# A change to a kernel

A Trainium2 kernel in Tile. Each change is traced through the code before it is run; then its result is given, and at the end why.

## The inputs

From the reference program:

~~~python
D_MODEL = 2048
BATCH = 1
SEQ = 256
DEPTH = 2
HEAD_DIM = 128
MIX_WIDTH = D_MODEL
A_HEADS = 4
A_NOPE = 128
A_ROPE = 64
A_V = 128
Q_LORA_RANK = 448
KV_LORA_RANK = 512
B_HEADS = 6
B_KV_HEADS = 2
B_GROUP = B_HEADS // B_KV_HEADS
GRID_W = 64
C_HEADS = 6
C_BRANCHES = ((128, 1), (512, 4), (2048, 16))
D_FF = 4 * D_MODEL
ROPE_THETA = 10000.0
Q_BLOCK = 128
EPS = 1e-6
NEG_INF = -1e30
IN_SIZES = (Q_LORA_RANK, KV_LORA_RANK, A_ROPE,
            B_HEADS * HEAD_DIM, B_KV_HEADS * HEAD_DIM, B_KV_HEADS * HEAD_DIM,
            C_HEADS * HEAD_DIM, C_HEADS * HEAD_DIM, C_HEADS * HEAD_DIM)
IN_WIDTH = sum(IN_SIZES)
OUT_SIZES = (A_HEADS * A_V, B_HEADS * HEAD_DIM, C_HEADS * HEAD_DIM)
kernel_name = "hymba_style_mla_gqa2d_dilated_encoder"
_drawn_inputs = setup_inputs
def setup_inputs(seed: int = 0) -> dict:
    key = jax.random.key(seed)
    ks = jax.random.split(key, 16)
    f32 = jnp.float32
    def nrm(k, shape, scale):
        return jax.random.normal(k, shape, f32) * scale
    def gain(k, shape):
        return 1.0 + 0.02 * jax.random.normal(k, shape, f32)
    return {
        "x": jax.random.normal(ks[0], (BATCH, SEQ, D_MODEL), f32),
        "ln1_g": gain(ks[1], (DEPTH, D_MODEL)),
        "w_in": nrm(ks[2], (DEPTH, D_MODEL, IN_WIDTH), D_MODEL ** -0.5),
        "g_q_a": gain(ks[3], (DEPTH, Q_LORA_RANK)),
        "w_uq": nrm(ks[4], (DEPTH, Q_LORA_RANK, A_HEADS * (A_NOPE + A_ROPE)), Q_LORA_RANK ** -0.5),
        "g_kv_a": gain(ks[5], (DEPTH, KV_LORA_RANK)),
        "w_ukv": nrm(ks[6], (DEPTH, KV_LORA_RANK, A_HEADS * (A_NOPE + A_V)), KV_LORA_RANK ** -0.5),
        "g_qn_b": gain(ks[7], (DEPTH, HEAD_DIM)),
        "g_kn_b": gain(ks[8], (DEPTH, HEAD_DIM)),
        "g_out": gain(ks[9], (DEPTH, MIX_WIDTH)),
        "w_out": nrm(ks[10], (DEPTH, MIX_WIDTH, D_MODEL), MIX_WIDTH ** -0.5),
        "ln2_g": gain(ks[11], (DEPTH, D_MODEL)),
        "w_ff1": nrm(ks[12], (DEPTH, D_MODEL, D_FF), D_MODEL ** -0.5),
        "w_ff2": nrm(ks[13], (DEPTH, D_FF, D_MODEL), D_FF ** -0.5),
        "ln_f_g": gain(ks[14], (D_MODEL,)),
    }
def setup_inputs(seed=0):
    import zlib
    import numpy as np
    out = dict(_drawn_inputs(seed))
    spreads = {}
    factors = {'g_q_a': 8.0,
     'g_kv_a': 4.593,
     'g_qn_b': 6.376,
     'g_kn_b': 6.73,
     'g_out': 2.99,
     'ln2_g': 3.117,
     'ln_f_g': 2.822}
    for name, (base, spread) in spreads.items():
        noise = np.random.default_rng([zlib.crc32(name.encode()), seed]).standard_normal(out[name].shape)
        drawn = base * np.exp(spread * noise) if base else spread * noise
        out[name] = __import__('jax').numpy.asarray(drawn.astype(out[name].dtype))
    for name, factor in factors.items():
        out[name] = (out[name] * factor).astype(out[name].dtype)
    return out
~~~

## The kernel

This version passes the check below. Parts that the changes do not touch are left out, as marked.

~~~python
import math
from collections import defaultdict
from contextlib import ExitStack
import concourse.bass as bass
import concourse.tile as tile
from concourse import mybir
from concourse.masks import make_identity
from concourse._compat import with_exitstack
F32 = mybir.dt.float32
F32R = mybir.dt.float32r
AF = mybir.ActivationFunctionType
ALU = mybir.AluOpType
AX = mybir.AxisListType
PSUM = bass.MemoryType.PSUM
P = 128
T = 256
D = 2048
KT = 16
DEPTH = 2
EPS = 1e-6
NG = 58
HL_BUFS = 5
RAW_BUFS = 3
WARM = 12
def split_chunks(n):
    return [n] if n <= 1024 else [n // 2, n // 2]
GROUP = {"s": 0, "a": 0, "b": 0, "u": 1, "v": 0, "c": 0, "o": 2, "p": 2, "w": 2, "f": 3, "g": 4}
NGROUP = 5
# ... lines 29 to 39 left out
    cols = {"ur": 1024, "o": 1280, "w": 1536}
    return [(n, cols.get(n, cols.get(n[0], 2048))) for n in names]
UNITS = layer_units()
POS = {n: i for i, (n, _) in enumerate(UNITS)}
# ... lines 44 to 53 left out
):
# ... lines 55 to 57 left out
    const = ctx.enter_context(tc.tile_pool(name="const", bufs=1))
    sb = ctx.enter_context(tc.tile_pool(name="sb", bufs=1))
    ps = ctx.enter_context(tc.tile_pool(name="ps", bufs=1, space=PSUM))
    uid = [0]
    def nm(s):
        uid[0] += 1
        return f"{s}_{uid[0]}"
    def ring(dt=F32):
        return sb.tile([P, 512], dt, tag="ring", name=nm("ring"), bufs=24)
    def hxt():
        return sb.tile([P, 512], F32R, tag="hx", name=nm("hx"), bufs=16)
    def t1k():
        return sb.tile([P, T], F32, tag="t", name=nm("t"), bufs=9)
    def z2():
        return sb.tile([P, 512], F32, tag="z2", name=nm("z2"), bufs=4)
    def stat(n):
        return sb.tile([P, n], F32, tag=f"st{n}", name=nm("st"), bufs=8)
    def accbank():
        return ps.tile([P, 512], F32, tag="acc", name=nm("acc"), bufs=4)
    def attbank():
        return ps.tile([P, 512], F32, tag="att", name=nm("att"), bufs=3)
# ... lines 79 to 97 left out
    def load_part(u, c0, c1):
        g, o, n = unit_src[u]
        if c0 == 0:
            raw_t[u] = sb.tile([P, 2048], F32, tag="raw", name=nm("raw"), bufs=RAW_BUFS)
        src = ws[g][o:o + P * n].rearrange("(p n) -> p n", n=n)
        sp.dma_start(out=raw_t[u][:, c0:c1], in_=src[:, c0:c1])
    def load_to(u):
        while loaded[0] < min(u, len(units)):
            load_part(loaded[0], 0, unit_src[loaded[0]][2])
            loaded[0] += 1
    def split_to(c):
        while splitted[0] < min(c, len(chunks)):
# ... lines 110 to 113 left out
            hi = sb.tile([P, 1024], F32R, tag="hi", name=nm("hi"), bufs=HL_BUFS)
            lo = sb.tile([P, 1024], F32R, tag="lo", name=nm("lo"), bufs=HL_BUFS)
# ... lines 116 to 121 left out
    ones = const.tile([P, P], F32, name="ones")
    pool.memset(ones, 1.0)
    small = ps.tile([P, 512], F32, name="small")
    for _ in range(WARM):
        pe.matmul(small[:, :P], ones, ones, start=True, stop=True)
    g_sb = const.tile([P, 2 * NG + 16], F32, name="g_sb")
    act.dma_start(out=g_sb, in_=gains)
    xt = [const.tile([P, 2 * T], F32, name=f"xt{g}") for g in range(8)]
    for g in range(8):
# ... lines 131 to 136 left out
    ident = const.tile([P, P], F32, name="ident")
    make_identity(nc, ident)
    nhalf = const.tile([P, 16], F32, name="nhalf")
    pool.memset(nhalf, -0.5)
    def xs(m):
        return xt[m // 2][:, (m % 2) * T:(m % 2 + 1) * T]
    def gcol(l, base, k):
        c = l * NG + base + k
        return g_sb[:, c:c + 1]
    G_LN1, G_LN2, G_OUT, G_QA, G_KVA, G_QN, G_KN = 0, 16, 32, 48, 52, 56, 57
    def scaled_split(dst, src, g):
        act.activation(out=dst[:, :T], in_=src, func=AF.Copy, scale=g)
        dve.scalar_tensor_tensor(out=dst[:, T:], in0=src, scalar=g, in1=dst[:, :T].bitcast(F32),
                                 op0=ALU.mult, op1=ALU.subtract)
    def new_acc():
        return sb.tile([P, T], F32, tag="sacc", name=nm("sacc"), bufs=3)
    def add_sq(acc, src, first, n=P):
        if first:
            pool.tensor_tensor(out=acc[:n], in0=src, in1=src, op=ALU.mult)
            return
        s = sb.tile([P, 512], F32, tag="sq", name=nm("sq"), bufs=2)
        pool.tensor_tensor(out=s[:n, :T], in0=src, in1=src, op=ALU.mult)
        pool.tensor_tensor(out=acc[:n], in0=acc[:n], in1=s[:n, :T], op=ALU.add)
    nsum = [0]
    def sums_tile():
        nsum[0] += 1
        c = 16 * (nsum[0] % 8)
        return small[:, c:c + 16]
    def token_sums(b, col, src):
        for tb in range(2):
            pe.matmul(b[:, col + tb:col + tb + 1], src[:, tb * P:(tb + 1) * P], ones[:, 0:1],
                      start=True, stop=True)
    def rsqrt_mean(sums, n, w):
        ms = stat(w)
        r = stat(w)
        dve.tensor_scalar(out=ms, in0=sums, scalar1=1.0 / n, scalar2=EPS, op0=ALU.mult, op1=ALU.add)
        pool.tensor_tensor(out=r, in0=ms, in1=nhalf[:, :w], op=ALU.pow)
        return r
    def bcast_diag(r):
        d = t1k()
        for i in range(2):
            dve.tensor_scalar(out=d[:, i * P:(i + 1) * P], in0=ident, scalar1=r[:, i:i + 1], scalar2=None,
                              op0=ALU.mult)
        return d
    def bcast_mm(d):
        b = small[:, T:]
        for i in range(2):
            pe.matmul(b[:, i * P:(i + 1) * P], ones, d[:, i * P:(i + 1) * P], start=True, stop=True)
        return b
    def bcast_copy(b):
        t = rb_tile()
        act.activation(out=t, in_=b, func=AF.Copy)
        return t
    def rb_tile():
        return sb.tile([P, T], F32, tag="rb", name=nm("rb"), bufs=3)
    def zevac(acc, dst):
        t = t1k()
        act.activation(out=t, in_=acc[:, T:], func=AF.Copy)
        dve.tensor_tensor(out=dst, in0=acc[:, :T], in1=t, op=ALU.add)
    def resid3(acc, m):
        t = t1k()
        act.activation(out=t, in_=acc[:, T:], func=AF.Copy)
        dve.tensor_tensor(out=xs(m), in0=acc[:, :T], in1=xs(m), op=ALU.add)
        pool.tensor_tensor(out=xs(m), in0=xs(m), in1=t, op=ALU.add)
    def resid(acc, m):
        dve.tensor_tensor(out=xs(m), in0=acc[:, :T], in1=xs(m), op=ALU.add)
        dve.tensor_tensor(out=xs(m), in0=acc[:, T:], in1=xs(m), op=ALU.add)
    sched = defaultdict(list)
    nslots = len(units)
# ... lines 206 to 208 left out
    def wtile(i, t, w=P):
        ids = unit_chunks[i]
        per = chunks[ids[0]][2] // w
        c = ids[t // per]
        o = (t % per) * w
        return hi_t[c][:, o:o + w], lo_t[c][:, o:o + w]
    def mm_tile(i, t0, srcs, acc):
        n = len(srcs)
        for k in range(n):
            h, lo = wtile(i, t0 + k)
            s = srcs[k]
            pe.matmul(acc, h, s, start=k == 0, stop=False)
            pe.matmul(acc[:, T:], lo, s[:, :T], start=False, stop=k == n - 1)
    def layer(l):
        base = l * per_layer
        st = layer_state[l]
        def at(name, pos, f, d=0):
            i = POS[name] if isinstance(name, str) else name
            sched[base + i + d, pos].append(f)
        def define(name, f, e):
            slot_pe[base + POS[name]], slot_ev[base + POS[name]] = f, e
        hx = st["hx"]
        def load_tables():
            st["ta"] = ring()
            act.dma_start(out=st["ta"], in_=tabs[0])
            st["tb"] = ring()
            act.dma_start(out=st["tb"], in_=tabs[1])
        def gain_tables():
            for k, gi in (("tbq", G_QN), ("tbk", G_KN)):
                t = ring()
                dve.tensor_scalar(out=t, in0=st["tb"], scalar1=gcol(l, gi, 0), scalar2=None, op0=ALU.mult)
                st[k] = t
        def rope32(z, tab):
            zc = z.rearrange("p (a t) -> p a t", t=T)
            t2 = z2()
            c = tab[:, 0:T].unsqueeze(1).to_broadcast([P, 2, T])
            s_ = tab[:, T:2 * T].unsqueeze(1).to_broadcast([P, 2, T])
            v2 = t2.rearrange("p (a t) -> p a t", t=T)
            for eng, d, s in ((dve, 96, 64), (pool, 0, 32), (pool, 32, 0), (pool, 64, 96)):
                eng.tensor_tensor(out=v2[d:d + 32], in0=zc[s:s + 32], in1=s_[s:s + 32], op=ALU.mult)
            pool.tensor_tensor(out=zc, in0=zc, in1=c, op=ALU.mult)
            return z, t2
        def rope_add(t1, t2):
            d = ring()
            dve.tensor_tensor(out=d, in0=t1, in1=t2, op=ALU.add)
            return d
        def gemm_acc(name, t0, srcs, acc=None):
            if acc is None:
                acc = accbank()
            mm_tile(base + POS[name], t0, srcs, acc)
            return acc
        at("s1", "post", load_tables)
        at("s3", "post", gain_tables)
        def a_ev(m, acc):
            st["z", m] = t1k()
            zevac(acc, st["z", m])
        def a_hi(m):
            z = st["z", m]
            d = ring(F32R)
            st.setdefault("cq" if m < 4 else "ckv", []).append(d)
            g = gcol(l, G_QA, m) if m < 4 else gcol(l, G_KVA, m - 4)
            act.activation(out=d[:, :T], in_=z, func=AF.Copy, scale=g)
        def a_lo(m):
            z = st["z", m]
            d = st["cq"][m] if m < 4 else st["ckv"][m - 4]
            g = gcol(l, G_QA, m) if m < 4 else gcol(l, G_KVA, m - 4)
            dve.scalar_tensor_tensor(out=d[:, T:], in0=z, scalar=g, in1=d[:, :T].bitcast(F32),
                                     op0=ALU.mult, op1=ALU.subtract)
            if m == 3:
                st["kr"] = sb.tile([P, T], F32, tag="kr", name=nm("kr"), bufs=1)
                dve.tensor_copy(out=st["kr"][64:128], in_=z[64:128])
        def a_sq(m):
            z = st["z", m]
            if m % 4 == 0:
                st["accq" if m < 4 else "acckv"] = new_acc()
            if m == 3:
                add_sq(st["accq"], z[0:64], False, 64)
            else:
                add_sq(st["accq" if m < 4 else "acckv"], z, m % 4 == 0)
        for m in range(8):
            for f in (a_hi, a_lo, a_sq):
                at("s3" if m < 4 else f"a{m}", "post", lambda f=f, m=m: f(m), 1)
        def mk_s(c):
            def f():
                if c == 0:
                    st["accs"] = [accbank() for _ in range(4)]
                for k in range(4):
                    s = hx[4 * c + k]
                    for m in range(4):
                        h, lo = wtile(base + POS[f"s{c}"], 4 * k + m)
                        a = st["accs"][m]
                        pe.matmul(a, h, s, start=c + k == 0, stop=False)
                        pe.matmul(a[:, T:], lo, s[:, :T], start=False, stop=c + k == 6)
            def e():
                if c == 3:
                    for m in range(4):
                        a_ev(m, st["accs"][m])
            define(f"s{c}", f, e)
        def mk_a(m):
            def f():
                st["acc"] = gemm_acc(f"a{m}", 0, hx, attbank() if m < 6 else None)
            define(f"a{m}", f, lambda: a_ev(m, st["acc"]))
        for m in range(4):
            mk_s(m)
            mk_a(4 + m)
        def sums(key, *srcs):
            def f():
                b = st["sum_" + key] = sums_tile()
                for i, s in enumerate(srcs):
                    token_sums(b, 2 * i, s())
            return f
        def diag(key):
            def f():
                st["diag"] = bcast_diag(st[key])
            return f
        def bmm():
            st["bc"] = bcast_mm(st["diag"])
        def bcp(key):
            def f():
                st[key] = bcast_copy(st["bc"])
            return f
        def r1_fin():
            r1 = st["r1"] = rsqrt_mean(st["sum_x"][:, 0:2], D, 2)
            st["r1sq"], st["r1h"] = stat(2), stat(2)
            dve.tensor_tensor(out=st["r1sq"], in0=r1, in1=r1, op=ALU.mult)
            dve.tensor_scalar(out=st["r1h"], in0=r1, scalar1=1.0 / math.sqrt(128), scalar2=None, op0=ALU.mult)
        at("a6", "ext", sums("x", lambda: st["accx"]))
        at("a7", "pre", r1_fin)
        at("a7", "post", diag("r1"))
        at("a7", "ext", bmm)
        at("b0", "pre", bcp("r1b"))
        def kpe():
            z, ta = st["kr"], st["ta"]
            k = ring()
            t1, t2 = t1k(), t1k()
            pool.tensor_tensor(out=t1[64:128], in0=z[64:128], in1=ta[64:128, 0:T], op=ALU.mult)
            dve.tensor_tensor(out=t2[64:96], in0=z[96:128], in1=ta[96:128, T:], op=ALU.mult)
            dve.tensor_tensor(out=t2[96:128], in0=z[64:96], in1=ta[64:96, T:], op=ALU.mult)
            dve.tensor_tensor(out=t1[64:128], in0=t1[64:128], in1=t2[64:128], op=ALU.add)
            dve.tensor_tensor(out=k[64:128, :T], in0=t1[64:128], in1=st["r1b"][64:128], op=ALU.mult)
            act.activation(out=k[0:64, :T], in_=k[64:128, :T], func=AF.Copy)
            st["kpe"] = k
        at("b0", "post", kpe)
        def rq_fin():
            b = st["sum_q"]
            t, r = stat(4), stat(4)
            dve.scalar_tensor_tensor(out=t[:, 0:2], in0=b[:, 0:2], scalar=1.0 / 448, in1=st["r1sq"],
                                     op0=ALU.mult, op1=ALU.mult)
            dve.scalar_tensor_tensor(out=t[:, 2:4], in0=b[:, 2:4], scalar=1.0 / 512, in1=st["r1sq"],
                                     op0=ALU.mult, op1=ALU.mult)
            dve.tensor_scalar(out=t, in0=t, scalar1=EPS, scalar2=None, op0=ALU.add)
            pool.tensor_tensor(out=r, in0=t, in1=nhalf[:, :4], op=ALU.pow)
            st["rq_r"] = r
        def rq_fin2():
            r = st["rq_r"]
            st["rqh"], st["rkv"] = stat(2), stat(2)
            dve.scalar_tensor_tensor(out=st["rqh"], in0=r[:, 0:2], scalar=1.0 / math.sqrt(192), in1=st["r1"],
                                     op0=ALU.mult, op1=ALU.mult)
            dve.tensor_tensor(out=st["rkv"], in0=r[:, 2:4], in1=st["r1"], op=ALU.mult)
        at("b0", "ext", sums("q", lambda: st["accq"], lambda: st["acckv"]))
        at("b1", "pre", rq_fin)
        at("b1", "post", rq_fin2)
        at("b1", "post", diag("rkv"))
        at("b1", "ext", bmm)
        at("un", "pre", bcp("rkvb"))
        def mk_b(m):
            def f():
                st["acc"] = gemm_acc(f"b{m}", 0, hx)
            def e():
                if m == 0:
                    st["bq"] = []
                    st["ssb"] = stat(16)
                if m % 2 == 0:
                    st["zb"] = z2()
                zevac(st["acc"], st["zb"][:, (m % 2) * T:(m % 2 + 1) * T])
            define(f"b{m}", f, e)
        for m in range(8):
            mk_b(m)
        def b_sq():
            s = st["sqb"] = sb.tile([P, 512], F32, tag="sq", name=nm("sq"), bufs=2)
            pool.tensor_tensor(out=s, in0=st["zb"], in1=st["zb"], op=ALU.mult)
        def b_rope(p):
            st["br", p] = rope32(st["zb"], st["tbq"] if p < 3 else st["tbk"])
        def b_rope2(p):
            st["bq"].append(rope_add(*st["br", p]))
        def b_sum_copy(p):
            dve.tensor_copy(out=st["ssb"][:, 4 * p:4 * p + 4], in_=st["sum_b"][:, 0:4])
        for p, name in enumerate(("un", "ur", "uk", "uv")):
            at(name, "pre", b_sq)
            at(name, "mid", lambda p=p: b_rope(p))
            at(name, "pre", lambda p=p: b_rope2(p), 2)
            at(name, "ext", sums("b", lambda: st["sqb"], lambda: st["sqb"][:, T:]))
            at(name, "pre", lambda p=p: b_sum_copy(p), 1)
        def rb_fin():
            ssv = st["ssb"].rearrange("p (h t) -> p h t", t=2)
            t, r = stat(16), stat(16)
            tv = t.rearrange("p (h t) -> p h t", t=2)
            r1sq = st["r1sq"].unsqueeze(1).to_broadcast([P, 8, 2])
            dve.scalar_tensor_tensor(out=tv, in0=ssv, scalar=1.0 / 128, in1=r1sq, op0=ALU.mult, op1=ALU.mult)
            dve.tensor_scalar(out=t, in0=t, scalar1=EPS, scalar2=None, op0=ALU.add)
            pool.tensor_tensor(out=r, in0=t, in1=nhalf[:, :16], op=ALU.pow)
            st["rb_r"] = r
        def rb_fin2():
            rv = st["rb_r"].rearrange("p (h t) -> p h t", t=2)
            r1 = st["r1"].unsqueeze(1)
            rs = st["rbh"] = stat(16)
            rsv = rs.rearrange("p (h t) -> p h t", t=2)
            dve.scalar_tensor_tensor(out=rsv[:, 0:6], in0=rv[:, 0:6], scalar=1.0 / math.sqrt(128),
                                     in1=r1.to_broadcast([P, 6, 2]), op0=ALU.mult, op1=ALU.mult)
            dve.tensor_tensor(out=rsv[:, 6:8], in0=rv[:, 6:8], in1=r1.to_broadcast([P, 2, 2]), op=ALU.mult)
            st["rk0"], st["rk1"] = rs[:, 12:14], rs[:, 14:16]
        def kb_scale(j):
            def f():
                b = bcast_copy(st["bc"])
                k = st["bq"][3][:, j * T:(j + 1) * T]
                pool.tensor_tensor(out=k, in0=k, in1=b, op=ALU.mult)
            return f
        at("v0", "pre", rb_fin)
        at("v0", "post", rb_fin2)
        for j in range(2):
            at(f"v{j}", "post", diag(f"rk{j}"))
            at(f"v{j}", "ext", bmm)
            at(f"v{j + 1}", "pre", kb_scale(j))
        def un_pe():
            st["accs"] = [gemm_acc("un", 4 * h, st["cq"]) for h in range(4)]
        def un_ev(j):
            d = ring()
            for k in range(2):
                zevac(st["accs"][2 * j + k], d[:, k * T:(k + 1) * T])
            st.setdefault("qn", []).append(d)
        def ur_pe():
            st["accs"] = [gemm_acc("ur", 4 * j, st["cq"]) for j in range(2)]
        def ur_ev():
            st["zr"] = z2()
            for k in range(2):
                zevac(st["accs"][k], st["zr"][:, k * T:(k + 1) * T])
        def ur_rope():
            st["qrr"] = rope32(st["zr"], st["ta"])
        def ur_rope2():
            st["qr"] = rope_add(*st["qrr"])
        def uk_pe():
            st["accs"] = [gemm_acc("uk", 4 * h, st["ckv"]) for h in range(4)]
        def uk_ev(j):
            d = ring()
            for k in range(2):
                s = d[:, k * T:(k + 1) * T]
                zevac(st["accs"][2 * j + k], s)
                pool.tensor_tensor(out=s, in0=s, in1=st["rkvb"], op=ALU.mult)
            st.setdefault("kn", []).append(d)
        def v_mm(name, srcs, k0, kt):
            for k in range(4):
                h, lo = wtile(base + POS[name], k, 512)
                s = srcs[k0 + k]
                first, last = k0 + k == 0, k0 + k == kt - 1
                for tb in range(2):
                    a = st["accv"][tb]
                    sh = s[:, tb * P:(tb + 1) * P]
                    sl = s[:, T + tb * P:T + (tb + 1) * P]
                    pe.matmul(a, sh, h, start=first, stop=False)
                    pe.matmul(a, sh, lo, start=False, stop=False)
                    pe.matmul(a, sl, h, start=False, stop=last)
        def v_ev(scale):
            vs = [ring(), ring()]
            for tb in range(2):
                act.activation(out=vs[tb], in_=st["accv"][tb], func=AF.Copy, scale=scale[:, tb:tb + 1])
            return vs
        def uv_pe():
            st["accv"] = [accbank(), accbank()]
            v_mm("uv", st["ckv"], 0, 4)
        def uv_ev():
            st["va"] = v_ev(st["rkv"])
        define("un", un_pe, lambda: un_ev(1))
        at("un", "post", lambda: un_ev(0))
        define("ur", ur_pe, ur_ev)
        define("uk", uk_pe, lambda: uk_ev(1))
        at("uk", "post", lambda: uk_ev(0))
        define("uv", uv_pe, uv_ev)
        at("b5", "mid", ur_rope)
        at("b6", "pre", ur_rope2)
        def mk_v(k):
            def f():
                if k % 4 == 0:
                    st["accv"] = [accbank(), accbank()]
                v_mm(f"v{k}", hx, (k % 4) * 4, 16)
            def e():
                if k % 4 == 3:
                    st.setdefault("v", []).append(v_ev(st["r1"]))
            define(f"v{k}", f, e)
        for k in range(8):
            mk_v(k)
        def c_tables():
            src = ring()
            act.dma_start(out=src, in_=tabs[2])
            st["tc"] = src
            st["mask"] = ring()
            act.dma_start(out=st["mask"], in_=tabs[3])
        def c_tables2():
            st["cc"], st["sc"] = ring(), ring()
            for t, o in ((st["cc"], 0), (st["sc"], T)):
                src = st["tc"][:, o:o + T]
                dve.tensor_copy(out=t[:, :T], in_=src)
                dve.tensor_tensor(out=t[:, T:], in0=src, in1=st["r1b"], op=ALU.mult)
        at("uv", "post", c_tables)
        at("v2", "post", c_tables2)
        def mk_c(m):
            def f():
                st["acc"] = gemm_acc(f"c{m}", 0, hx)
            def e():
                if m == 0:
                    st["cqk"] = []
                if m % 2 == 0:
                    st["zc"] = z2()
                zevac(st["acc"], st["zc"][:, (m % 2) * T:(m % 2 + 1) * T])
            define(f"c{m}", f, e)
        def c_rope():
            z = st["zc"]
            t2 = z2()
            for eng, d, s in ((dve, 0, 64), (pool, 64, 0)):
                eng.tensor_tensor(out=t2[d:d + 64], in0=z[s:s + 64], in1=st["sc"][s:s + 64], op=ALU.mult)
            pool.tensor_tensor(out=z, in0=z, in1=st["cc"], op=ALU.mult)
            st["crr"] = z, t2
        def c_rope2():
            st["cqk"].append(rope_add(*st["crr"]))
        for m in range(12):
            mk_c(m)
        for h in range(6):
            at(POS["c0"] + 2 * h + 2, "pre", c_rope)
            at(POS["c0"] + 2 * h + 2, "post", c_rope2)
        def s_mm(g, h, hs):
            b = hs["s"] = attbank()
            for tb in range(2):
                o = b[:, tb * T:(tb + 1) * T]
                ts_ = slice(tb * P, (tb + 1) * P)
                if g == "A":
                    c0 = (h % 2) * T
                    q = st["qn"][h // 2][:, c0:c0 + T]
                    k = st["kn"][h // 2][:, c0:c0 + T]
                    r0 = (h % 2) * 64
                    qr = st["qr"][r0:r0 + 64, (h // 2) * T:(h // 2 + 1) * T]
                    kr = st["kpe"][r0:r0 + 64, :T]
                    pe.matmul(o, q[:, ts_], k, start=True, stop=False)
                    pe.matmul(o, qr[:, ts_], kr, start=False, stop=True)
                elif g == "B":
                    q = st["bq"][h // 2][:, (h % 2) * T:(h % 2 + 1) * T]
                    k = st["bq"][3][:, (h // 3) * T:(h // 3 + 1) * T]
                    pe.matmul(o, q[:, ts_], k, start=True, stop=True)
                else:
                    qk = st["cqk"][h]
                    pe.matmul(o, qk[:, ts_], qk[:, T:], start=True, stop=True)
        def s_max(g, h, hs):
            p = hs["p"] = sb.tile([P, 512], F32, tag="pp", name=nm("p"), bufs=3)
            b = hs["s"]
            mx, nb = stat(2), stat(2)
            pv, bv = p.rearrange("p (a t) -> p a t", t=T), b.rearrange("p (a t) -> p a t", t=T)
            if g == "C":
                for tb in range(2):
                    dve.scalar_tensor_tensor(out=pv[:, tb], in0=bv[:, tb], scalar=st["r1h"][:, tb:tb + 1],
                                             in1=st["mask"][:, tb * T:(tb + 1) * T], op0=ALU.mult, op1=ALU.add)
                dve.tensor_reduce(out=mx, in_=pv, axis=AX.X, op=ALU.max)
                dve.tensor_scalar(out=nb, in0=mx, scalar1=-1.0, scalar2=None, op0=ALU.mult)
                hs["sc"], hs["src"] = None, p
            else:
                sc = st["rqh"] if g == "A" else st["rbh"][:, 2 * h:2 * h + 2]
                dve.tensor_reduce(out=mx, in_=bv, axis=AX.X, op=ALU.max)
                dve.scalar_tensor_tensor(out=nb, in0=mx, scalar=-1.0, in1=sc, op0=ALU.mult, op1=ALU.mult)
                hs["sc"], hs["src"] = sc, b
            hs["nb"] = nb
        def s_exp(hs):
            den = hs["den"] = stat(2)
            sc = hs["sc"]
            for tb in range(2):
                act.activation(out=hs["p"][:, tb * T:(tb + 1) * T], in_=hs["src"][:, tb * T:(tb + 1) * T],
                               func=AF.Exp, bias=hs["nb"][:, tb:tb + 1],
                               scale=1.0 if sc is None else sc[:, tb:tb + 1], accum_out=den[:, tb:tb + 1])
        def s_norm(hs):
            rec = stat(2)
            dve.reciprocal(out=rec, in_=hs["den"])
            for tb in range(2):
                o = hs["p"][:, tb * T:(tb + 1) * T]
                dve.tensor_scalar(out=o, in0=o, scalar1=rec[:, tb:tb + 1], scalar2=None, op0=ALU.mult)
        def transp(hs):
            b = hs["tb"] = attbank()
            p = hs["p"]
            for kb in range(2):
                for tb in range(2):
                    pe.transpose(b[:, kb * T + tb * P:kb * T + (tb + 1) * P],
                                 p[:, tb * T + kb * P:tb * T + (kb + 1) * P], ident)
        def t_copy(hs):
            t = hs["pt"] = sb.tile([P, 512], F32, tag="pp", name=nm("pt"), bufs=3)
            act.activation(out=t, in_=hs["tb"], func=AF.Copy)
        def pv_mm(g, h, hs):
            b = hs["pv"] = attbank()
            for kb in range(2):
                if g == "A":
                    v = st["va"][kb][:, h * P:(h + 1) * P]
                elif g == "B":
                    v = st["v"][0][kb][:, (h // 3) * P:(h // 3 + 1) * P]
                else:
                    c = 2 + h
                    v = st["v"][c // 4][kb][:, (c % 4) * P:(c % 4 + 1) * P]
                pe.matmul(b[:, :T], v, hs["pt"][:, kb * T:(kb + 1) * T], start=kb == 0, stop=kb == 1)
        def o_ev(g, h, hs):
            o = sb.tile([P, T], F32, tag="o", name=nm("o"), bufs=6)
            act.activation(out=o, in_=hs["pv"][:, :T], func=AF.Copy)
            if h == 0:
                st["o" + g] = []
                st["acc" + g] = new_acc()
            add_sq(st["acc" + g], o, h == 0)
            st["o" + g].append(o)
        heads = [("A", h, POS["b7"] + h) for h in range(4)]
        heads += [("B", h, POS["v2"] + h) for h in range(6)]
        heads += [("C", h, POS["c2"] + 2 * h) for h in range(6)]
        for (g, h, s) in heads:
            hs = {}
            at(s + 2, "ext", lambda g=g, h=h, hs=hs: pv_mm(g, h, hs))
            at(s + 1, "ext", lambda hs=hs: transp(hs))
            at(s, "ext", lambda g=g, h=h, hs=hs: s_mm(g, h, hs))
            at(s + 3, "pre", lambda g=g, h=h, hs=hs: o_ev(g, h, hs))
            at(s + 2, "pre", lambda hs=hs: t_copy(hs))
            at(s + 1, "pre", lambda g=g, h=h, hs=hs: s_max(g, h, hs))
            at(s + 1, "mid", lambda hs=hs: s_exp(hs))
            at(s + 1, "mid", lambda hs=hs: s_norm(hs))
        def grp_fin(g, n):
            st["r" + g] = rsqrt_mean(st["sum_" + g][:, 0:2], n, 2)
        def grp_mix(g, h, kt):
            o = st["o" + g][h]
            dve.scalar_tensor_tensor(out=o, in0=o, scalar=gcol(l, G_OUT, kt), in1=st["rb" + g], op0=ALU.mult,
                                     op1=ALU.mult)
            d = ring(F32R)
            act.activation(out=d[:, :T], in_=o, func=AF.Copy)
            pool.tensor_tensor(out=d[:, T:], in0=o, in1=d[:, :T].bitcast(F32), op=ALU.subtract)
            st.setdefault("mixed", {})[kt] = d
        for (g, name, n, k0, per) in (("A", "v4", 4, 0, 2), ("B", "c2", 6, 4, 2), ("C", "o3", 6, 10, 2)):
            s = POS[name]
            at(s, "ext", sums(g, lambda g=g: st["acc" + g]))
            at(s + 1, "pre", lambda g=g, n=n: grp_fin(g, n * P))
            at(s + 1, "post", diag("r" + g))
            at(s + 1, "ext", bmm)
            at(s + 2, "pre", bcp("rb" + g))
            for h in range(n):
                at(s + 2 + h // per, "post", lambda g=g, h=h, kt=k0 + h: grp_mix(g, h, kt))
        def x_hi(m, nst, gbase, nl):
            if gbase is None:
                return
            d = hxt()
            act.activation(out=d[:, :T], in_=xs(m), func=AF.Copy, scale=gcol(nl, gbase, m))
            nst["hx"].append(d)
        def x_lo(m, nst, gbase, nl):
            if gbase is None:
                return
            d = nst["hx"][m if gbase == G_LN1 else X2_ORDER.index(m)]
            dve.scalar_tensor_tensor(out=d[:, T:], in0=xs(m), scalar=gcol(nl, gbase, m),
                                     in1=d[:, :T].bitcast(F32), op0=ALU.mult, op1=ALU.subtract)
        def x_sq(m, first, nst, gbase):
            if first:
                nst["accx"] = new_acc()
            s = nst["accx"] if first else sb.tile([P, 512], F32, tag="sq", name=nm("sq"), bufs=2)
            act.activation(out=s[:, :T], in_=xs(m), func=AF.Square)
            if not first:
                pool.tensor_tensor(out=nst["accx"], in0=nst["accx"], in1=s[:, :T], op=ALU.add)
            if gbase is None:
                c = DEPTH * NG + m
                dve.tensor_scalar(out=xs(m), in0=xs(m), scalar1=g_sb[:, c:c + 1], scalar2=None, op0=ALU.mult)
        def next_x(name, ms, first, nst, gbase, nl):
            if name is None:
                for m in ms:
                    x_hi(m, nst, gbase, nl)
                for m in ms:
                    x_lo(m, nst, gbase, nl)
                for m in ms:
                    x_sq(m, False, nst, gbase)
                return
            for m in ms:
                at(name, "post", lambda m=m: x_hi(m, nst, gbase, nl), 1)
                at(name, "post", lambda m=m: x_lo(m, nst, gbase, nl), 1)
                at(name, "post", lambda m=m: x_sq(m, first, nst, gbase), 1)
        st2 = {"hx": []}
        def mk_o(m):
            def f():
                st["acc"] = gemm_acc(f"o{m}", 0, [st["mixed"][k] for k in range(10)])
            define(f"o{m}", f, lambda: resid(st["acc"], m))
        def mk_p(m):
            def f():
                st["acc"] = gemm_acc(f"p{m}", 0, [st["mixed"][k] for k in range(16)])
            define(f"p{m}", f, lambda: resid3(st["acc"], m))
            next_x(f"p{m}", [m], m == 8, st2, G_LN2, l)
        def mk_w(j):
            def f():
                st["accs"] = [gemm_acc(f"w{j}", 6 * k, [st["mixed"][10 + c] for c in range(6)]) for k in range(2)]
            def e():
                for k in range(2):
                    (resid if j == 3 else resid3)(st["accs"][k], 2 * j + k)
                if j == 3:
                    next_x(None, [6, 7], False, st2, G_LN2, l)
            define(f"w{j}", f, e)
            if j < 3:
                next_x(f"w{j}", [2 * j, 2 * j + 1], False, st2, G_LN2, l)
        for m in range(8):
            mk_o(m)
# ... lines 708 to 711 left out
        def mk_f(i):
            m = i % 16
            def f():
                st2["acc", m] = gemm_acc(f"f{i}", 0, st2["hx"])
            def ev():
                acc = st2.pop(("acc", m))
                if m == 0:
                    st2["u"] = []
                z = t1k()
                zevac(acc, z)
                dve.scalar_tensor_tensor(out=z, in0=z, scalar=0.0, in1=st2["r2b"], op0=ALU.max, op1=ALU.mult)
                d = ring(F32R)
                act.activation(out=d[:, :T], in_=z, func=AF.Square)
                pool.tensor_tensor(out=z, in0=z, in1=z, op=ALU.mult)
                dve.tensor_tensor(out=d[:, T:], in0=z, in1=d[:, :T].bitcast(F32), op=ALU.subtract)
                st2["u"].append(d)
            if i < 2:
                define(f"f{i}", f, lambda: None)
                at("f2", "post", ev)
            else:
                define(f"f{i}", f, ev)
        def r2_sum():
            st2["sum"] = sums_tile()
            token_sums(st2["sum"], 0, st2["accx"])
        def r2_fin():
            st["r2"] = rsqrt_mean(st2["sum"][:, 0:2], D, 2)
        def r2_cp():
            st2["r2b"] = bcast_copy(st["bc"])
        at("f0", "ext", r2_sum)
        at("f1", "pre", r2_fin)
        at("f1", "post", diag("r2"))
        at("f1", "ext", bmm)
        at("f2", "pre", r2_cp)
        def mk_g(i):
            q, m = divmod(i, 16)
            def f():
                st["acc"] = gemm_acc(f"g{i}", 0, st2["u"])
            nxt = (layer_state[l + 1], G_LN1, l + 1) if l + 1 < DEPTH else (final_state, None, None)
            def e():
                resid(st["acc"], m)
                if i == 63:
                    next_x(None, [m], False, *nxt)
            define(f"g{i}", f, e)
            if 48 <= i < 63:
                next_x(f"g{i}", [m], m == 0, *nxt)
# ... lines 757 to 772 left out
    def run(i, pos):
        for f in sched.pop((i, pos), ()):
            f()
# ... lines 776 to 794 left out
        eng = pool if j >= 6 else dve
        eng.tensor_tensor(out=vv, in0=vv, in1=rfb.unsqueeze(1).to_broadcast([P, 2, T]), op=ALU.mult)
        q = act if j % 2 else sp
        q.dma_start(out=out[j], in_=xt[j])
def _tables():
    import numpy as np
    def inv(dim):
        e = -np.arange(0, dim, 2, dtype=np.float32) / np.float32(dim)
        return np.power(10000.0, e.astype(np.float64)).astype(np.float32)
    pos = np.arange(T, dtype=np.float32)
    row = np.repeat(np.arange(T // 64, dtype=np.float32), 64)
    col = np.tile(np.arange(64, dtype=np.float32), T // 64)
    p = np.arange(P)
    def cs(ang, second):
        a = ang.astype(np.float64)
        s = np.sin(a)
        s[second] = -s[second]
        return np.concatenate([np.cos(a), s], axis=1).astype(np.float32)
    i64 = inv(64)[p % 32][:, None]
    ta = cs(i64 * pos[None, :], p % 64 >= 32)
    tb = cs(i64 * np.where((p < 64)[:, None], row[None, :], col[None, :]).astype(np.float32), p % 64 >= 32)
# ... lines 816 to 828 left out
    def mcols(w, starts, kt):
        blk = [w[:, s:s + P].reshape(kt, P, P).transpose(1, 0, 2).reshape(P, kt * P) for s in starts]
        return np.concatenate(blk, axis=1)
    def put_in(g, a):
        parts[g].append(np.ascontiguousarray(a).reshape(-1))
# ... lines 834 to 847 left out
            def put(a, g=l * NGROUP + GROUP[kind]):
                put_in(g, a)
# ... lines 850 to 880 left out
def _gains(inp):
    import numpy as np
    cols = []
    for l in range(DEPTH):
        cols += [inp["ln1_g"][l].reshape(16, P).T, inp["ln2_g"][l].reshape(16, P).T,
                 inp["g_out"][l].reshape(16, P).T]
        qa = inp["g_q_a"][l]
        cols.append(np.concatenate([qa, np.zeros(64, qa.dtype)]).reshape(4, P).T)
        cols.append(inp["g_kv_a"][l].reshape(4, P).T)
        cols += [inp["g_qn_b"][l].reshape(P, 1), inp["g_kn_b"][l].reshape(P, 1)]
    cols.append(inp["ln_f_g"].reshape(16, P).T)
    return np.ascontiguousarray(np.concatenate(cols, axis=1))
def kernel(**inputs):
# ... lines 894 to 906 left out
    a = {n: nc.dram_tensor(f"in_{n}_dram", v.shape, mybir.dt.from_np(v.dtype), kind="ExternalInput").ap()
         for n, v in arrays.items()}
    o = nc.dram_tensor("out_0_dram", (8, P, 2 * T), F32, kind="ExternalOutput").ap()
# ... lines 910 to 916 left out
~~~

## The check

Each version is built for the chip and then run in the instruction-level simulator with its race detector on. The run must end, and the outputs must be finite and agree with the reference within bounds. A version can fail by a data race, a semaphore race, a deadlock, NaN or inf, wrong values, a read of memory that it has not written, or a refusal by the build. The simulator fills memory that was never written with NaN and refuses most reads of bytes that still belong to an earlier tile. Tile gives a tile its slot at its first write; tiles of one tag take their slots in the order in which the code first writes them, while other ready work may be reordered; a deadlock over slots is found when the kernel is built.

## Change 1, to the kernel above

~~~diff
--- before.py
+++ after.py
@@ -249,9 +249,13 @@
             pool.tensor_tensor(out=zc, in0=zc, in1=c, op=ALU.mult)
             return z, t2
         def rope_add(t1, t2):
-            d = ring()
-            dve.tensor_tensor(out=d, in0=t1, in1=t2, op=ALU.add)
-            return d
+            dve.tensor_tensor(out=t1, in0=t1, in1=t2, op=ALU.add)
+            return t1
+        def split_tile(z, eng):
+            hi, lo = ring(F32R), ring(F32R)
+            act.activation(out=hi, in_=z, func=AF.Copy)
+            eng.tensor_tensor(out=lo, in0=z, in1=hi.bitcast(F32), op=ALU.subtract)
+            return hi, lo
         def gemm_acc(name, t0, srcs, acc=None):
             if acc is None:
                 acc = accbank()
@@ -339,14 +343,16 @@
         at("b0", "pre", bcp("r1b"))
         def kpe():
             z, ta = st["kr"], st["ta"]
-            k = ring()
+            k = ring(F32R)
             t1, t2 = t1k(), t1k()
             pool.tensor_tensor(out=t1[64:128], in0=z[64:128], in1=ta[64:128, 0:T], op=ALU.mult)
             dve.tensor_tensor(out=t2[64:96], in0=z[96:128], in1=ta[96:128, T:], op=ALU.mult)
             dve.tensor_tensor(out=t2[96:128], in0=z[64:96], in1=ta[64:96, T:], op=ALU.mult)
             dve.tensor_tensor(out=t1[64:128], in0=t1[64:128], in1=t2[64:128], op=ALU.add)
-            dve.tensor_tensor(out=k[64:128, :T], in0=t1[64:128], in1=st["r1b"][64:128], op=ALU.mult)
-            act.activation(out=k[0:64, :T], in_=k[64:128, :T], func=AF.Copy)
+            dve.tensor_tensor(out=t1[64:128], in0=t1[64:128], in1=st["r1b"][64:128], op=ALU.mult)
+            dve.tensor_copy(out=t1[0:64], in_=t1[64:128])
+            act.activation(out=k[:, :T], in_=t1, func=AF.Copy)
+            dve.tensor_tensor(out=k[:, T:], in0=t1, in1=k[:, :T].bitcast(F32), op=ALU.subtract)
             st["kpe"] = k
         at("b0", "post", kpe)
         def rq_fin():
@@ -390,7 +396,11 @@
         def b_rope(p):
             st["br", p] = rope32(st["zb"], st["tbq"] if p < 3 else st["tbk"])
         def b_rope2(p):
-            st["bq"].append(rope_add(*st["br", p]))
+            z = rope_add(*st["br", p])
+            if p < 3:
+                st["bq"].append(split_tile(z, pool))
+            else:
+                st["zk"] = z
         def b_sum_copy(p):
             dve.tensor_copy(out=st["ssb"][:, 4 * p:4 * p + 4], in_=st["sum_b"][:, 0:4])
         for p, name in enumerate(("un", "ur", "uk", "uv")):
@@ -420,8 +430,10 @@
         def kb_scale(j):
             def f():
                 b = bcast_copy(st["bc"])
-                k = st["bq"][3][:, j * T:(j + 1) * T]
-                pool.tensor_tensor(out=k, in0=k, in1=b, op=ALU.mult)
+                k = st["zk"][:, j * T:(j + 1) * T]
+                dve.tensor_tensor(out=k, in0=k, in1=b, op=ALU.mult)
+                if j == 1:
+                    st["bq"].append(split_tile(st["zk"], dve))
             return f
         at("v0", "pre", rb_fin)
         at("v0", "post", rb_fin2)
@@ -432,10 +444,11 @@
         def un_pe():
             st["accs"] = [gemm_acc("un", 4 * h, st["cq"]) for h in range(4)]
         def un_ev(j):
-            d = ring()
+            d = st["zq", j] = sb.tile([P, 512], F32, tag="pp", name=nm("zq"), bufs=5)
             for k in range(2):
                 zevac(st["accs"][2 * j + k], d[:, k * T:(k + 1) * T])
-            st.setdefault("qn", []).append(d)
+        def un_split(j):
+            st.setdefault("qn", []).append(split_tile(st["zq", j], pool))
         def ur_pe():
             st["accs"] = [gemm_acc("ur", 4 * j, st["cq"]) for j in range(2)]
         def ur_ev():
@@ -445,16 +458,17 @@
         def ur_rope():
             st["qrr"] = rope32(st["zr"], st["ta"])
         def ur_rope2():
-            st["qr"] = rope_add(*st["qrr"])
+            st["qr"] = split_tile(rope_add(*st["qrr"]), dve)
         def uk_pe():
             st["accs"] = [gemm_acc("uk", 4 * h, st["ckv"]) for h in range(4)]
         def uk_ev(j):
-            d = ring()
+            d = st["zq", j] = sb.tile([P, 512], F32, tag="pp", name=nm("zq"), bufs=5)
             for k in range(2):
                 s = d[:, k * T:(k + 1) * T]
                 zevac(st["accs"][2 * j + k], s)
                 pool.tensor_tensor(out=s, in0=s, in1=st["rkvb"], op=ALU.mult)
-            st.setdefault("kn", []).append(d)
+        def uk_split(j):
+            st.setdefault("kn", []).append(split_tile(st["zq", j], pool))
         def v_mm(name, srcs, k0, kt):
             for k in range(4):
                 h, lo = wtile(base + POS[name], k, 512)
@@ -468,9 +482,12 @@
                     pe.matmul(a, sh, lo, start=False, stop=False)
                     pe.matmul(a, sl, h, start=False, stop=last)
         def v_ev(scale):
-            vs = [ring(), ring()]
+            vs = [(ring(F32R), ring(F32R)) for _ in range(2)]
             for tb in range(2):
-                act.activation(out=vs[tb], in_=st["accv"][tb], func=AF.Copy, scale=scale[:, tb:tb + 1])
+                act.activation(out=vs[tb][0], in_=st["accv"][tb], func=AF.Copy, scale=scale[:, tb:tb + 1])
+            for tb in range(2):
+                dve.scalar_tensor_tensor(out=vs[tb][1], in0=st["accv"][tb], scalar=scale[:, tb:tb + 1],
+                                         in1=vs[tb][0].bitcast(F32), op0=ALU.mult, op1=ALU.subtract)
             return vs
         def uv_pe():
             st["accv"] = [accbank(), accbank()]
@@ -479,6 +496,9 @@
             st["va"] = v_ev(st["rkv"])
         define("un", un_pe, lambda: un_ev(1))
         at("un", "post", lambda: un_ev(0))
+        for j in range(2):
+            at("b2", "mid", lambda j=j: un_split(j))
+            at("b6", "mid", lambda j=j: uk_split(j))
         define("ur", ur_pe, ur_ev)
         define("uk", uk_pe, lambda: uk_ev(1))
         at("uk", "post", lambda: uk_ev(0))
@@ -528,35 +548,41 @@
             pool.tensor_tensor(out=z, in0=z, in1=st["cc"], op=ALU.mult)
             st["crr"] = z, t2
         def c_rope2():
-            st["cqk"].append(rope_add(*st["crr"]))
+            st["crr"] = rope_add(*st["crr"])
+        def c_rope3():
+            st["cqk"].append(split_tile(st["crr"], dve))
         for m in range(12):
             mk_c(m)
         for h in range(6):
             at(POS["c0"] + 2 * h + 2, "pre", c_rope)
-            at(POS["c0"] + 2 * h + 2, "post", c_rope2)
+            at(POS["c0"] + 2 * h + 2, "mid", c_rope2)
+            at(POS["c0"] + 2 * h + 2, "post", c_rope3)
+        def mm3(o, a, b, asl, bsl, start, stop):
+            pe.matmul(o, a[0][asl], b[0][bsl], start=start, stop=False)
+            pe.matmul(o, a[0][asl], b[1][bsl], start=False, stop=False)
+            pe.matmul(o, a[1][asl], b[0][bsl], start=False, stop=stop)
         def s_mm(g, h, hs):
             b = hs["s"] = attbank()
+            every = slice(None)
             for tb in range(2):
                 o = b[:, tb * T:(tb + 1) * T]
-                ts_ = slice(tb * P, (tb + 1) * P)
+                def cols(c0, n=P):
+                    return slice(c0, c0 + n)
                 if g == "A":
                     c0 = (h % 2) * T
-                    q = st["qn"][h // 2][:, c0:c0 + T]
-                    k = st["kn"][h // 2][:, c0:c0 + T]
-                    r0 = (h % 2) * 64
-                    qr = st["qr"][r0:r0 + 64, (h // 2) * T:(h // 2 + 1) * T]
-                    kr = st["kpe"][r0:r0 + 64, :T]
-                    pe.matmul(o, q[:, ts_], k, start=True, stop=False)
-                    pe.matmul(o, qr[:, ts_], kr, start=False, stop=True)
+                    r = slice((h % 2) * 64, (h % 2) * 64 + 64)
+                    kp = st["kpe"]
+                    mm3(o, st["qn"][h // 2], st["kn"][h // 2], (every, cols(c0 + tb * P)), (every, cols(c0, T)),
+                        True, False)
+                    mm3(o, st["qr"], (kp[:, :T], kp[:, T:]), (r, cols((h // 2) * T + tb * P)), (r, cols(0, T)),
+                        False, True)
                 elif g == "B":
-                    q = st["bq"][h // 2][:, (h % 2) * T:(h % 2 + 1) * T]
-                    k = st["bq"][3][:, (h // 3) * T:(h // 3 + 1) * T]
-                    pe.matmul(o, q[:, ts_], k, start=True, stop=True)
+                    mm3(o, st["bq"][h // 2], st["bq"][3], (every, cols((h % 2) * T + tb * P)),
+                        (every, cols((h // 3) * T, T)), True, True)
                 else:
-                    qk = st["cqk"][h]
-                    pe.matmul(o, qk[:, ts_], qk[:, T:], start=True, stop=True)
+                    mm3(o, st["cqk"][h], st["cqk"][h], (every, cols(tb * P)), (every, cols(T, T)), True, True)
         def s_max(g, h, hs):
-            p = hs["p"] = sb.tile([P, 512], F32, tag="pp", name=nm("p"), bufs=3)
+            p = hs["p"] = sb.tile([P, 512], F32, tag="pp", name=nm("p"), bufs=5)
             b = hs["s"]
             mx, nb = stat(2), stat(2)
             pv, bv = p.rearrange("p (a t) -> p a t", t=T), b.rearrange("p (a t) -> p a t", t=T)
@@ -594,19 +620,21 @@
                     pe.transpose(b[:, kb * T + tb * P:kb * T + (tb + 1) * P],
                                  p[:, tb * T + kb * P:tb * T + (kb + 1) * P], ident)
         def t_copy(hs):
-            t = hs["pt"] = sb.tile([P, 512], F32, tag="pp", name=nm("pt"), bufs=3)
-            act.activation(out=t, in_=hs["tb"], func=AF.Copy)
+            hi, lo = hs["pt"] = [sb.tile([P, 512], F32R, tag="pp", name=nm("pt"), bufs=5) for _ in range(2)]
+            act.activation(out=hi, in_=hs["tb"], func=AF.Copy)
+            dve.tensor_tensor(out=lo, in0=hs["tb"], in1=hi.bitcast(F32), op=ALU.subtract)
         def pv_mm(g, h, hs):
             b = hs["pv"] = attbank()
+            every = slice(None)
             for kb in range(2):
                 if g == "A":
-                    v = st["va"][kb][:, h * P:(h + 1) * P]
+                    v, c = st["va"][kb], h
                 elif g == "B":
-                    v = st["v"][0][kb][:, (h // 3) * P:(h // 3 + 1) * P]
+                    v, c = st["v"][0][kb], h // 3
                 else:
-                    c = 2 + h
-                    v = st["v"][c // 4][kb][:, (c % 4) * P:(c % 4 + 1) * P]
-                pe.matmul(b[:, :T], v, hs["pt"][:, kb * T:(kb + 1) * T], start=kb == 0, stop=kb == 1)
+                    v, c = st["v"][(2 + h) // 4][kb], (2 + h) % 4
+                mm3(b[:, :T], v, hs["pt"], (every, slice(c * P, (c + 1) * P)), (every, slice(kb * T, (kb + 1) * T)),
+                    kb == 0, kb == 1)
         def o_ev(g, h, hs):
             o = sb.tile([P, T], F32, tag="o", name=nm("o"), bufs=6)
             act.activation(out=o, in_=hs["pv"][:, :T], func=AF.Copy)
~~~

### Trace

1. The hunks, in order.
 - `rope_add` adds in place into `t1` (tag z2) instead of a ring tile. New `split_tile` writes two F32R ring tiles.
 - `kpe`: `k` becomes F32R, hi in columns 0:256 and lo in 256:512. `t1[0:64]` is newly written.
 - `b_rope2`: `bq[0..2]` become hi/lo pairs, and `zk` holds the third-index key tile.
 - `kb_scale`: scales `zk` on dve, and splits it at j = 1.
 - `un_ev`/`uk_ev`: write a pp tile; `un_split`/`uk_split` run at b2 mid and b6 mid.
 - `ur_rope2` splits its result.
 - `v_ev`: four ring tiles, the lo half on dve reading the accumulator bank.
 - `c_rope2` moves to mid; `c_rope3` splits at post.
 - `mm3`: `s_mm` and `pv_mm` use three matmuls per product. pp goes from 3 to 5 buffers. `t_copy` writes two pp tiles.

2. Slot order. The runner is partly left out, but printed uses fix much of it. `c_rope` at c2 "pre" reads `zc` made by c1's evacuation, so evacuations of one slot precede the next slot's pre. `diag` at a7 post precedes `bmm` at a7 ext. `b_sq` is scheduled at un, ur, uk, uv for pairs 0 to 3, which gives b0 b1 un b2 b3 ur b4 b5 uk b6 b7 uv v0; `layer_units` itself is left out.

3. Are the new names defined before use? un's two evacuations end before b2, so `un_split` finds `("zq",0)` and `("zq",1)`. uk overwrites both keys later and `uk_split` at b6 mid follows. `qr` is made at b6 pre, and head A0 runs at b7 ext. `b_rope2` runs two slots after its name: b3, b5, b7, v1. At v1 pre it is registered ahead of `kb_scale(0)`, so `zk` exists. `kb_scale(1)` at v2 pre appends index 3, before head B0 at v2 ext. `cqk[h]` is appended at post and read at ext. The names hold in order.

4. Does the ring tag (24 slots) run out? Live tiles in code order:
 - After s3: ta, tbq, tbk = 3 (tb is dead). cq 4 and ckv 4 give 11; kpe gives 12.
 - b2 mid: qn 2 pairs, 16. b3 pre: bq[0], 18.
 - ur reads cq for the last time: 14. b5 pre: bq[1], 16. `ur_rope` is ta's last read: 15. uk mid is tbq's last: 14.
 - b6 pre: qr, 16. b6 mid: kn, 20. b7 pre: bq[2], 22.
 - uv's matmuls free ckv: 18. uv mid frees tbk: 17. `c_tables` at uv post: 19. `v_ev`: 23, even if head A1 has not yet freed qn[0] and kn[0].
 - v1 ext frees the rest of A's keys and queries. v2 pre: tc, mask, bq 6, va 4, plus bq[3] 2 = 14.
 - v2 post adds cc, sc and frees tc: 15. v3 adds 4: 19; va ends at v3 ext.

5. The later ring peak. At c6 post: mask, cc, sc 3; v 8; mixed 4 from A and 6 from B = 10; the current cqk pair 2. Sum 23. At c6 ext head C1's product is the last reader of `v[0]`, giving 19, and the pair of C2 is also read for its scores. At o5 onwards only mixed grows, to 16, with v gone after o2. `u` takes 16 from f2, after mixed. The peak is 23 against 24, so every new tile has a slot whose earlier readers precede it in the code.

6. z2 has 4 buffers and now holds results longer. At b4: zb1, its t2, zr, zb2 = 4. b5 pre splits pair 1 and frees two. b5 mid adds the t2 of ur: 3. uk mid adds the t2 of pair 2: 4. b6 pre frees zr and its t2, then zb3 makes 3. `zk` stays until v2 pre, with only its own t2 beside it at uv; the c tiles start later. In c, zc is released at post before the next pair's second-slot work. Four suffice.

7. pp has 5. uk's two tiles end at b6 mid; the first `s_max` is at uv pre. In steady state, slot v2 holds hi and lo of one head and p of the next, 3 at once; the transposes and products at ext end them. un holds 2 alone. No cycle arises here.

8. Space. pp grows by 4096 bytes. Visible bytes per partition: ring 49152, hx 32768, xt 16384, raw 24576, hi and lo 40960, t 9216, z2 8192, sacc 3072, sq 4096, rb 3072, kr 1024, pp 10240, o 6144, ones and ident 1024, g_sb 544, nhalf 64, stats padded 1024. Sum 211552. The Trainium skill's SBUF page gives about 208 KiB usable. This leaves about 1,200. A left-out allocation could matter, but the printed parts fit.

9. Operand legality. `mm3` gives both operands as F32R, as `mm_tile` does. `split_tile` on pool reads only SBUF. `t_copy` and `v_ev` on dve take one PSUM input each, within the PSUM page's limit of one tensor input. The ACT and DVE reads of one bank are ordered, since the lo half needs hi. In `kpe`, `t1[64:128]` is written, then `t1[0:64]`, so the ACT copy of all 128 partitions reads no unwritten byte. K = 64 rows at 64:128 match on both operands.

10. Accumulation. In head A, tb = 0: start is on the first of six matmuls only and stop on the sixth; tb = 1 restarts the bank's bits after tb 0's group is finished. The data of tb 0 stays, since the PSUM page says only bits are cleared. In `pv_mm` start is at kb 0's first, stop at kb 1's third, six matmuls into `b[:, :T]`.

11. Values. hi·hi + hi·lo + lo·hi omits only lo·lo, the form `mm_tile` and `v_mm` use for projections. V columns: B uses h // 3; C h = 5 gives tile 1, block 3. The C key half remains columns 256:512, carrying r1b. `k` scaling uses `zk` halves before the split at j = 1. Is the in-place add safe? `b_sq` reads `zb` before the rope multiplies it, and Tile orders the rest.

12. Weighing. The closest places are the ring peak of 23 of 24 and the 1440-byte margin. The riskiest new access is the allocation by `v_ev` at uv, closed by `v_mm("uv", st["ckv"], 0, 4)`, which releases four tiles first. No printed line leads to a fault; a pass is forecast, with unseen allocations or ordering the remaining doubt.

Verdict before the run: it passes the check (chance of passing: 79 in 100).

### Result

The version passed the check.

## Why change 1 passed

A near version deadlocked:

~~~text
DeadlockException: Deadlock detected!
Tile z2_236_1179 (needed by I-1182, InstTensorTensor from kernel.py::195) is waiting for a slot of tag 'z2' of pool 'sb' (bufs=4); all of that tag's slots are held by z2_207_1015, z2_213_1064, z2_221_1112, z2_233_1169.
Tile acc_242_1201 (needed by I-1202, InstMatmult from kernel.py::220) is waiting for a slot of tag 'acc' of pool 'ps' (bufs=4); all of that tag's slots are held by acc_225_1125, acc_226_1134, acc_227_1143, acc_228_1152.
Tile raw_247_1244 (needed by I-1245, InstDMACopy from kernel.py::103) is waiting for a slot of tag 'raw' of pool 'sb' (bufs=3); all of that tag's slots are held by raw_206_1013, raw_220_1110, raw_232_1167.
[cut]
~~~

From that version to this one:

~~~diff
--- before.py
+++ after.py
@@ -445,5 +445,5 @@
             st["accs"] = [gemm_acc("un", 4 * h, st["cq"]) for h in range(4)]
         def un_ev(j):
-            d = st["zq", j] = z2()
+            d = st["zq", j] = sb.tile([P, 512], F32, tag="pp", name=nm("zq"), bufs=5)
             for k in range(2):
                 zevac(st["accs"][2 * j + k], d[:, k * T:(k + 1) * T])
@@ -463,5 +463,5 @@
             st["accs"] = [gemm_acc("uk", 4 * h, st["ckv"]) for h in range(4)]
         def uk_ev(j):
-            d = st["zq", j] = z2()
+            d = st["zq", j] = sb.tile([P, 512], F32, tag="pp", name=nm("zq"), bufs=5)
             for k in range(2):
                 s = d[:, k * T:(k + 1) * T]
~~~

The tag `z2`, with four slots, is full around uk. By code order, `zr` (from `ur_ev`), pair 2's `zb`, the `t2` of `ur_rope` and the `t2` of `b_rope` at uk "mid" are all live there, which makes four of four. The first two go free only after later adds and splits: `ur_rope2` at "b6" "pre" and `b_rope2` two slots after uk. So uk's two evacuation tiles find no free slot of `z2` there, and another tag is one cure. The line `d = st["zq", j] = sb.tile([P, 512], F32, tag="pp", name=nm("zq"), bufs=5)` gives them one whose first head use, `s_max` at uv, comes after `uk_split` at "b6" "mid".

The near version had `z2()` there. Its message fits that count: `z2_236_1179`, wanted by an `InstTensorTensor`, is likely the first add of `zevac` in `uk_ev(0)`. The four holders are likely the four tiles above. `acc_225_1125` to `acc_228_1152` are likely uk's four accumulators, held until they are evacuated, so `acc_242_1201` waits behind them.

The rule, that a tile waits for a slot of its own tag, comes from the message. The message does not show why the later add in `ur_rope2` was not taken first. The deadlock arose in the build, so no program existed.

On a chip. No chip run of this version is shown, and a pass in the simulator leaves that open.

The trace in hindsight. Step 6 decided it: it counts `z2` at four of four after uk mid, and step 7 shows `pp` free for uk's tiles. The recount agrees with the ring peak of 23 and the 211552 bytes.

Step 12 is false in "The closest places are the ring peak of 23 of 24 and the 1440-byte margin": `z2` is full at 4 of 4, which is closer. It also named `v_ev` as riskiest, where the near version broke on `z2`.

Steps 2 to 7 rest on the slot order of `layer_units`, which is left out. The pass settles the doubts about unseen allocations and ordering for the build and simulator only.

To carry over. When a change keeps tiles of a rotating tag alive longer or adds tiles to it, count the live tiles of that tag at its fullest slot against `bufs`, and where it is full, check that the release the new tile needs is not coded after that tile's first write.
